# Transformer block with gated and sparse attention, modulation and feed-forward stages

A Trainium2 kernel in Tile, and a series of changes to it. Each change is traced through the code, then its result is given.

The kernel keeps a residual of 8 × 128 features by 512 tokens in the four `xs` tiles and adds branches to it through `add_out`, scaled by a gate column. Most weights stream through `wr`, are split by SC and V (or GP) into a high and a low `F32R` half in `wh` and `wl`, and PE forms most weight products from three matmuls, as in `mm3`. The first two units of each `ffn` use plain products; the rest use seven products of half-size blocks, for which `prep` combines weights on GP and `combine` combines activations. Working tiles share slots by tag: fourteen of "a", four of "e", twenty of "d" in SBUF, and two, four and two PSUM banks of "g", "b" and "c". Generators interleave independent work in the code, and dependencies tracked per tile, together with slot releases, order the engines.

## The inputs

The reference program's inputs, by name, type and shape:

~~~text
x: float32 [1, 512, 1024]
c: float32 [1, 1024]
ctx: float32 [1, 256, 1024]
c_ctx: float32 [1024]
w_mod: float32 [1, 1024, 6144]
b_mod: float32 [1, 6144]
norm1_g: float32 [1, 1024]
w_in: float32 [1, 1024, 3104]
gla_gate_up: float32 [1, 2, 16, 256]
gla_gate_bias: float32 [1, 2, 256]
gla_norm_g: float32 [1, 128]
diff_q_norm_g: float32 [1, 64]
diff_k_norm_g: float32 [1, 64]
diff_lambda_q: float32 [1, 2, 64]
diff_lambda_k: float32 [1, 2, 64]
diff_norm_g: float32 [1, 128]
w_out: float32 [1, 1024, 1024]
norm2_g: float32 [1, 1024]
w_ffn_in: float32 [1, 1024, 5632]
w_ffn_out: float32 [1, 2816, 1024]
c_2: float32 [1, 1024]
positions_2: int32 [1, 512]
w_ada_2: float32 [1, 1024, 9216]
b_ada_2: float32 [1, 9216]
g_ffn1_2: float32 [1, 1024]
w_ffn1_in_2: float32 [1, 1024, 5632]
w_ffn1_down_2: float32 [1, 2816, 1024]
g_mix_2: float32 [1, 1024]
w_in_2: float32 [1, 1024, 3944]
g_cq_2: float32 [1, 384]
w_uq_2: float32 [1, 384, 768]
g_ckv_2: float32 [1, 256]
w_uk_2: float32 [1, 256, 512]
w_uv_2: float32 [1, 256, 512]
rel_bias_2: float32 [32, 8]
w_o_a_2: float32 [1, 512, 1024]
w_o_b_2: float32 [1, 512, 1024]
w_out_2: float32 [1, 1024, 1024]
g_ffn2_2: float32 [1, 1024]
w_ffn2_in_2: float32 [1, 1024, 5632]
w_ffn2_down_2: float32 [1, 2816, 1024]
g_final_2: float32 [1024]
~~~

## The kernel

This version passes the check below. Parts that the changes do not touch are left out, as marked.

~~~python
from contextlib import ExitStack
from itertools import islice
import numpy as np
import concourse.bass as bass
import concourse.tile as tile
from concourse import mybir
from concourse._compat import with_exitstack
F32 = mybir.dt.float32
F32R = mybir.dt.float32r
BF16 = mybir.dt.bfloat16
I32 = mybir.dt.int32
U8 = mybir.dt.uint8
AF = mybir.ActivationFunctionType
ALU = mybir.AluOpType
AX = mybir.AxisListType
NT = 512
NCX = 256
KD = 8
EPS = 1e-6
BIG = 1.0e30
TAKEN = -3.0e38
LEVELS = (64, 32, 16, 8, 4, 2, 1)
GROUPS = ((0, 5), (5, 5), (10, 5), (15, 7))
NHID = 22
NA, NE, ND = 14, 4, 20
PG, PB, PC = 2, 4, 2
def _bucket_steps():
    n_at = list(range(0, 8)) + [8, 12, 16, 23, 32, 46, 64, 91]
    order, steps = [15], [-float(1 << 30)]
    for b in range(14, -1, -1):
        order.append(b)
        steps.append(-(n_at[b + 1] - 1.0))
    for b in range(1, 16):
        order.append(16 + b)
        steps.append(float(n_at[b]))
    return order, steps
def _constants():
    p = np.arange(128)
    cols = {}
    cols["ident"] = np.eye(128)
    perm = np.zeros((128, 128))
    perm[p, p ^ 16] = 1.0
    cols["perm"] = perm
    cols["dmask"] = (np.arange(32)[None, :] == (p % 32)[:, None]) * 1.0
    t = np.arange(NT)
    row, col = (t // 64).astype(np.float32), (t % 64).astype(np.float32)
# ... lines 47 to 50 left out
    tok = lambda a: a.reshape(4, 128, 64).transpose(1, 0, 2).reshape(128, 256)
    cols["cos"] = tok(np.cos(ang.astype(np.float64)))
    cols["sin"] = tok(np.sin(ang.astype(np.float64)) * sgn)
    i, j = np.arange(128)[None, :], np.arange(128)[:, None]
    x = i ^ j
    lv = [((x >= h) & (x < 2 * h)) * 1.0 for h in LEVELS[1:]] + [(x == 0) * 1.0]
    cols["levels"] = np.concatenate(lv, axis=1)
    seg = np.ones((128, NT))
    seg[:, ::128] = 0.0
    cols["seg"] = seg
    freq = (np.float32(10000.0) ** (np.float32(-2.0) * np.arange(16, dtype=np.float32) / np.float32(32))).astype(np.float32)
    cols["freq"] = np.broadcast_to(freq, (128, 16))
    steps = np.zeros(32)
    steps[:31] = _bucket_steps()[1]
    steps[31] = float(1 << 30)
    cols["steps"] = steps[p % 32][:, None]
    cols["q4mask"] = ((np.arange(32) // 8)[None, :] == (p // 32)[:, None]) * 1.0
    cr = np.zeros((128, 128))
    cr[0, :64] = 1.0
    cols["chunkrow"] = cr
    ck = np.zeros((128, 64))
    ck[0] = -BIG
    cols["chunkkey"] = ck
    return {k: np.ascontiguousarray(v, np.float32) for k, v in cols.items()}
_CONST_A = ("ident", "perm", "dmask", "freq", "steps", "q4mask")
def _feat(v):
    v = np.asarray(v)
    v = v.reshape(v.shape[:-1] + (v.shape[-1] // 128, 128))
    return np.moveaxis(v, -1, 0)
def _rows(w, kt):
    w = np.asarray(w)
    m = w.shape[1] // 128
    return np.ascontiguousarray(w.reshape(kt, 128, m, 128).transpose(2, 1, 0, 3)).reshape(m, 128, kt * 128)
def _modw(w):
    w = np.asarray(w)
    n = w.shape[1] // 1024
    return np.ascontiguousarray(w.reshape(8, 128, n, 8, 4, 32).transpose(2, 0, 1, 4, 3, 5)).reshape(n, 8, 128, 1024)
_SMALLS = (
# ... lines 89 to 92 left out
def pack(inp):
# ... lines 94 to 118 left out
    sm["rb"] = np.tile(rb, (4, 1))
    sm["rb_prev"] = np.tile(rp, (4, 1))
# ... lines 121 to 132 left out
    w = g["w_in"][0]
    gq, gk, gv, gr, gd, dq, dk, dv = np.split(w, np.cumsum([256, 256, 512, 512, 32, 512, 512])[:7], axis=1)
    out["w_fm"] = _rows(np.concatenate([gk, gq, gr], axis=1), 8)
    out["w_gd"] = np.ascontiguousarray(np.tile(gd.reshape(8, 128, 32).transpose(1, 0, 2), (1, 1, 4))).reshape(128, 1024)
    def tokw(v, per):
        kt, n = v.shape[0] // 128, v.shape[1]
        return np.ascontiguousarray(v.reshape(kt // per, per, 128, n).transpose(0, 2, 1, 3)).reshape(kt // per, 128, per * n)
# ... lines 140 to 145 left out
    out["gate_up"] = np.ascontiguousarray(gu.reshape(32, 4, 128).transpose(1, 0, 2)).reshape(128, 128)
    out["w_out"] = _rows(g["w_out"][0], 8)
    def ffn(a, b, name):
        t = _rows(a, 8)
        out[name + "_in"] = np.ascontiguousarray(t.reshape(2, NHID, 128, 1024).transpose(1, 2, 0, 3)).reshape(NHID, 128, 2048)
        for i, (k0, n) in enumerate(GROUPS):
            out[f"{name}_out{i}"] = _rows(b[k0 * 128:(k0 + n) * 128], n)
    ffn(g["w_ffn_in"][0], g["w_ffn_out"][0], "f0")
    ffn(g["w_ffn1_in_2"][0], g["w_ffn1_down_2"][0], "f1")
    ffn(g["w_ffn2_in_2"][0], g["w_ffn2_down_2"][0], "f2")
    w = g["w_in_2"][0]
    qa, ka, va, qi, ki, wi, cq, ckv, kr, gl = np.split(w, np.cumsum([512, 64, 64, 512, 64, 8, 384, 256, 32])[:9], axis=1)
    misc = np.concatenate([va, kr, wi, np.zeros((1024, 24), np.float32)], axis=1)
    out["w2"] = _rows(np.concatenate([qi, ki, ki, misc, qa, ka, ka, gl], axis=1), 8)
# ... lines 160 to 168 left out
    return out
@with_exitstack
def kernel_body(ctx: ExitStack, tc: tile.TileContext, A: dict, out: bass.AP, dbg=None):
    nc = tc.nc
    V, SC, PE, GP = nc.vector, nc.scalar, nc.tensor, nc.gpsimd
    const = ctx.enter_context(tc.tile_pool(name="const", bufs=1))
    sp = ctx.enter_context(tc.tile_pool(name="s", bufs=1))
    sq_p = ctx.enter_context(tc.tile_pool(name="sq", bufs=5))
    wr = ctx.enter_context(tc.tile_pool(name="wr", bufs=3))
    wh = ctx.enter_context(tc.tile_pool(name="wh", bufs=8))
    wl = ctx.enter_context(tc.tile_pool(name="wl", bufs=8))
    dram = ctx.enter_context(tc.tile_pool(name="dram", bufs=1, space=bass.MemoryType.DRAM))
    tiny = ctx.enter_context(tc.tile_pool(name="tiny", bufs=10))
    ps_p = ctx.enter_context(tc.tile_pool(name="ps", bufs=1, space=bass.MemoryType.PSUM))
    def S(name, dt=F32):
        return sp.tile([128, 1024], dt, tag="a", name=name, bufs=NA)
    def E(name, dt=F32):
        return sp.tile([128, 1024], dt, tag="e", name=name, bufs=NE)
    def D(name, dt=F32):
        return sp.tile([128, 1024], dt, tag="d", name=name, bufs=ND)
    def SQ(name):
        return sq_p.tile([128, 256], F32, tag="sq", name=name)
    def T(name, n=4, dt=F32):
        t = tiny.tile([128, 16], dt, tag="t", name=name)
        return t[:, :n]
    def M(name, n=8):
        t = tiny.tile([128, 16], F32, tag="m", name=name, bufs=8)
        return t[:, :n]
    def G(name="g"):
        return ps_p.tile([128, 512], F32, tag="g", name=name, bufs=PG)
    def B(name="a"):
        return ps_p.tile([128, 512], F32, tag="b", name=name, bufs=PB)
    def C(name="c"):
        return ps_p.tile([128, 512], F32, tag="c", name=name, bufs=PC)
    def see(name, ap):
        if dbg is not None and name in dbg:
            nc.sync.dma_start(out=dbg[name], in_=ap)
    c3 = const.tile([128, 24], F32, name="c3")
    nc.scalar.dma_start(out=c3, in_=A["c3"])
    widths = {"ident": 128, "perm": 128, "dmask": 32, "freq": 16, "steps": 1, "q4mask": 32}
    ca = const.tile([128, sum(widths.values())], F32, name="ca")
# ... lines 210 to 215 left out
    smalls = const.tile([128, sum(w for _, w in _SMALLS)], F32, name="smalls")
    nc.scalar.dma_start(out=smalls, in_=A["smalls"])
    sm, o = {}, 0
    for n, w in _SMALLS:
        sm[n] = smalls[:, o:o + w]
        o += w
    xs = []
    def x_tiles(src, queue):
        xs[:] = [D(f"x{i}") for i in range(4)]
        for i in range(4):
            queue.dma_start(out=xs[i], in_=src[:, 2 * i:2 * i + 2, :])
    def xk(k):
        return xs[k // 2][:, (k % 2) * 512:(k % 2) * 512 + 512]
# ... lines 229 to 232 left out
    ones = const.tile([128, 128], F32, name="ones")
    V.memset(ones, 1.0)
    csil = const.tile([128, 24], F32, name="csil")
    SC.activation(csil, c3, AF.Silu)
    modx = const.tile([128, 48], F32, name="modx")
    modc = const.tile([128, 16], F32, name="modc")
    mod2 = const.tile([128, 72], F32, name="mod2")
    def mod_raw(src):
        raw = wr.tile([128, 1024], F32, tag="raw", name="raw")
        nc.sync.dma_start(out=raw, in_=src)
        return raw
    def mod_close(ps, dst, bias):
        t = SQ("modt")
        q8 = lambda a: a.rearrange("p (q r) -> p q r", r=32)
        V.tensor_tensor(q8(t), q8(ps), cs["dmask"].unsqueeze(1).to_broadcast([128, 8, 32]), op=ALU.mult)
        r = T("modr", 8)
        V.tensor_reduce(r, q8(t), axis=AX.X, op=ALU.add)
        V.tensor_tensor(dst, r, bias, op=ALU.add)
    def mod_mm(p, lhsT, src, first, last):
        for g in range(4):
            PE.matmul(p[32 * g:32 * g + 32, :256], lhsT=lhsT, rhs=src[:, 256 * g:256 * g + 256],
                      start=first, stop=last, tile_position=(0, 32 * g))
# ... lines 255 to 271 left out
    class Pieces:
        def __init__(self, tiles, width):
            self.tiles, self.width = tiles, width
        def __getitem__(self, key):
            i = key[1].start // self.width
            o = i * self.width
            return self.tiles[i][:, key[1].start - o:key[1].stop - o]
    def split_w(raw, n, eng=None):
        hi = wh.tile([128, 512], F32R, tag="hi", name="hi")
        lo = wl.tile([128, 512], F32R, tag="lo", name="lo")
        SC.copy(hi[:, :n], raw)
        (eng or V).tensor_tensor(lo[:, :n], raw, hi[:, :n].bitcast(F32), op=ALU.subtract)
        return hi, lo
    def load_w(src, n, eng=None, width=512):
        raw = wr.tile([128, 1024], F32, tag="raw", name="raw")
        nc.sync.dma_start(out=raw[:, :n], in_=src)
        ts = [split_w(raw[:, o:min(o + width, n)], min(width, n - o), eng) for o in range(0, n, width)]
        return tuple(Pieces(t, width) for t in zip(*ts))
    def mm3(ps, whi, wlo, xh, xl, first, last):
        PE.matmul(ps, lhsT=whi, rhs=xh, start=first, stop=False)
        PE.matmul(ps, lhsT=whi, rhs=xl, start=False, stop=False)
        PE.matmul(ps, lhsT=wlo, rhs=xh, start=False, stop=last)
    def mul(w, kt, ps, f, ks=None):
        hi, lo = w
        for k in ks or range(kt):
            c = slice(k * 128, k * 128 + 128)
            xh, xl = f(k)
            mm3(ps, hi[:, c], lo[:, c], xh, xl, k == 0, k == kt - 1)
    def half(f, hf):
        return lambda k: tuple(a[:, hf * 256:hf * 256 + 256] for a in f(k))
    def proj(src, kt, jobs, eng=None):
        w = load_w(src, kt * 128, eng)
        for ps, f in jobs:
            mul(w, kt, ps, f)
    def proj_halves(srcs, kt, outs, f):
        ws = [load_w(s, kt * 128) for s in srcs]
        for hf in range(2):
            for k in range(kt):
                c = slice(k * 128, k * 128 + 128)
                xh, xl = f(hf)(k)
                for (hi, lo), ps in zip(ws, outs):
                    mm3(ps[:, hf * 256:hf * 256 + 256], hi[:, c], lo[:, c], xh, xl, k == 0, k == kt - 1)
    def proj_tok(src, kt, per, n, toks):
        us = [load_w(src[u], per * n) for u in range(kt // per)]
        for f, evac in toks:
            ps = G("ptok")
            for k in range(kt):
                xh, xl = f(k)
                hi, lo = us[k // per]
                c = slice((k % per) * n, (k % per) * n + n)
                PE.matmul(ps[:, :n], lhsT=xh, rhs=hi[:, c], start=k == 0, stop=False)
                PE.matmul(ps[:, :n], lhsT=xh, rhs=lo[:, c], start=False, stop=False)
                PE.matmul(ps[:, :n], lhsT=xl, rhs=hi[:, c], start=False, stop=k == kt - 1)
            evac(ps[:, :n])
            yield
    def emit(*gens):
        for g in gens:
            for _ in g:
                pass
    def chain(*gens):
        for g in gens:
            yield from g
    def step(g, n):
        for _ in islice(g, n):
            pass
    def pipeline(units, fill=None, n=0):
        live, units = [], iter(units)
        while True:
# ... lines 340 to 348 left out
            if fill is not None:
                step(fill, n)
    def split(dst_hi, dst_lo, src):
        SC.copy(dst_hi, src)
        V.tensor_tensor(dst_lo, src, dst_hi.bitcast(F32), op=ALU.subtract)
    def rsq(v, n):
        y, t = T("rsy", n), T("rst", n)
        V.tensor_scalar(y.bitcast(I32), v.bitcast(I32), -0.5, 1597463007.0, op0=ALU.mult, op1=ALU.add)
        for _ in range(3):
            V.scalar_tensor_tensor(t, y, -0.5, y, op0=ALU.mult, op1=ALU.mult)
            V.tensor_tensor(t, t, v, op=ALU.mult)
            V.scalar_tensor_tensor(y, t, 1.5, y, op0=ALU.add, op1=ALU.mult)
        return y
    def norm_factor(src, name):
# ... lines 363 to 379 left out
        pr = C("nbc")
        PE.matmul(pr[:, :256], lhsT=ones, rhs=dg, start=True, stop=True)
        return pr[:, :256]
    def modulated(ks, src, r, gs, sh, dst):
        for k in ks:
            hi, lo, *t = dst(k)
            t = t[0] if t else SQ("mt")
            V.scalar_tensor_tensor(t, src(k), gs[:, k:k + 1], r, op0=ALU.mult, op1=ALU.mult)
            SC.activation(hi, t, AF.Identity, bias=sh[:, k:k + 1])
            V.scalar_tensor_tensor(lo, t, sh[:, k:k + 1], hi.bitcast(F32), op0=ALU.add, op1=ALU.subtract)
    def gains(g, scale, name):
        t = const.tile([128, 8], F32, name=name)
        V.scalar_tensor_tensor(t, scale, 1.0, g, op0=ALU.add, op1=ALU.mult)
        return t
    def pair(t):
        return t[:, 0:512], t[:, 512:1024]
    def xh_(hf):
        return lambda k: xk(k)[:, hf * 256:hf * 256 + 256]
    def norm_x(g, scale, sh, name):
        h, gs = [], []
        def go(hf):
            if not h:
                gs.append(gains(g, scale, name))
                h.extend(D(f"h{k}", F32R) for k in range(KD))
            r = norm_factor(xh_(hf), f"r{hf}")
            modulated(range(KD), xh_(hf), r, gs[0], sh, half(lambda k: pair(h[k]), hf))
        return (lambda k: pair(h[k])), go
    def add_out(ps, m, gate, hf=None):
        x = xk(m) if hf is None else xh_(hf)(m)
        V.scalar_tensor_tensor(x, ps, gate[:, m:m + 1], x, op0=ALU.mult, op1=ALU.add)
    def out_gemm(srcs, kt, f2, gate, after, halves=False, fill=0, last=None):
        if not halves:
            ms = range(4 if after is not None else KD)
            two = [(load_w(srcs[m], kt * 128), G("dn")) for m in range(2)]
            for ks in (range(kt - 1), range(kt - 1, kt)):
                for w, ps in two:
                    mul(w, kt, ps, f2(None), ks)
            for m in ms:
                if m < 2:
                    ps = two[m][1]
                else:
                    ps, w = G("dn"), load_w(srcs[m], kt * 128)
                    if m == KD - 1 and last is not None:
                        last()
                    mul(w, kt, ps, f2(None))
                add_out(ps, m, gate)
                if m > 1:
                    for _ in range(fill):
                        bg()
        else:
            ws = [load_w(srcs[m], kt * 128) for m in range(4)]
            pss = [B("dn") for _ in range(4)]
            for hf in range(2):
                for m in range(4):
                    mul(ws[m], kt, pss[m][:, hf * 256:hf * 256 + 256], f2(hf))
            for m in range(4):
                add_out(pss[m], m, gate)
        if after is not None:
            ms = range(4, KD)
            ws = [load_w(srcs[m], kt * 128) for m in ms]
            for hf in range(2):
                for m, w in zip(ms, ws):
                    ps = B("dn")
                    mul(w, kt, ps[:, :256], f2(hf))
                    add_out(ps[:, :256], m, gate, hf)
                after(hf)
    def by_half(f):
        return lambda hf: f if hf is None else half(f, hf)
    background = []
    def bg():
        while background:
            try:
                next(background[0])
                return
            except StopIteration:
                background.pop(0)
    def norm_f(g, scale, sh, name):
        N, tt, misc_ = {}, {}, []
        def go(hf):
            if not misc_:
                misc_.append(gains(g, scale, name))
                dsh = const.tile([128, 4], F32, name=name + "d")
                V.tensor_tensor(dsh, sh[:, 4:8], sh[:, 0:4], op=ALU.subtract)
                misc_.append(dsh)
            for kh in range(2):
                tt[kh, hf] = S(f"tt{kh}{hf}")
                N[kh, hf] = [D(f"hq{kh}{hf}", F32R) for _ in range(2)]
            r = norm_factor(xh_(hf), f"r{hf}")
            def dst(k):
                c = slice((k % 4) * 256, (k % 4) * 256 + 256)
                hi, lo = N[k // 4, hf]
                return hi[:, c], lo[:, c], tt[k // 4, hf][:, c]
            modulated(range(KD), xh_(hf), r, misc_[0], sh, dst)
        def combine():
            dsh = misc_[1]
            c = lambda j: slice(j * 256, j * 256 + 256)
            t11, t12, t21, t22 = tt[0, 0], tt[0, 1], tt[1, 0], tt[1, 1]
            def done(key, t, eng):
                hi, lo = N[key] = [S("hs", F32R) for _ in range(2)]
                SC.copy(hi, t)
                eng.tensor_tensor(lo, t, hi.bitcast(F32), op=ALU.subtract)
            V.tensor_tensor(t11, t12, t11, op=ALU.subtract)
            done("s1", t11, GP)
            for j in range(4):
                V.scalar_tensor_tensor(t12[:, c(j)], t22[:, c(j)], dsh[:, j:j + 1], t12[:, c(j)], op0=ALU.add, op1=ALU.subtract)
            for j in range(4):
                V.scalar_tensor_tensor(t22[:, c(j)], t22[:, c(j)], sh[:, 4 + j:5 + j], t11[:, c(j)], op0=ALU.add, op1=ALU.subtract)
            done("s2", t22, V)
            done("s3", t12, GP)
            for j in range(4):
                V.scalar_tensor_tensor(t21[:, c(j)], t21[:, c(j)], sh[:, 4 + j:5 + j], t22[:, c(j)], op0=ALU.add, op1=ALU.subtract)
            done("s4", t21, V)
        def f(hf):
            def at_(k):
                c = slice((k % 4) * 256, (k % 4) * 256 + 256)
                return tuple(a[:, c] for a in N[k // 4, hf])
            return at_
        return (N, f, combine), go
    def ffn(name, h, gate, after, fill=1, before=None):
        N, f, combine = h
        src = lambda i, x: A[name + "_in"][i][:, x * 1024:x * 1024 + 1024]
        def prep(i):
            a, b, n = S("wga"), S("wup"), S("wsum")
            nc.sync.dma_start(out=b, in_=src(i, 1))
            nc.sync.dma_start(out=a, in_=src(i, 0))
            q0, q1 = slice(0, 512), slice(512, 1024)
            GP.tensor_tensor(n[:, q0], b[:, q0], b[:, q1], op=ALU.add)
            GP.tensor_tensor(n[:, q1], n[:, q0], a[:, q0], op=ALU.subtract)
            GP.tensor_tensor(b[:, q0], a[:, q0], b[:, q0], op=ALU.subtract)
            w = {x: split_w(t, 512) for x, t in (("a11", a[:, q0]), ("a12", a[:, q1]))}
            GP.tensor_tensor(a[:, q0], a[:, q1], n[:, q1], op=ALU.subtract)
            for x, t in (("s1", n[:, q0]), ("s2", n[:, q1]), ("s3", b[:, q0]), ("s4", a[:, q0]), ("a22", b[:, q1])):
                w[x] = split_w(t, 512)
            return w
        def part(ps, w, key):
            (hi, lo), (xh, xl) = w, N[key]
            for k in range(4):
                cw, cx = slice(k * 128, k * 128 + 128), slice(k * 256, k * 256 + 256)
                mm3(ps, hi[:, cw], lo[:, cw], xh[:, cx], xl[:, cx], k == 0, k == 3)
        def seven(w):
            X, Y, W, Z = G("p15"), B("p24"), G("p63"), B("p7")
# ... lines 521 to 524 left out
            part(ps[0], w["a11"], (0, 0))
            SC.copy(c21, ps[0])
            part(ps[1], w["a12"], (1, 0))
            add(c11, c21, ps[1])
            SC.activation(c11, c11, AF.Silu)
            part(ps[2], w["s1"], "s1")
            part(ps[3], w["s2"], "s2")
            add(c21, c21, ps[3])
            add(c12, c21, ps[2])
            part(ps[4], w["s3"], "s3")
            add(c22, c12, ps[4])
            add(c21, c21, ps[4])
            part(ps[5], w["s4"], (1, 1))
            add(c12, c12, ps[5])
            SC.activation(c12, c12, AF.Silu)
            part(ps[6], w["a22"], "s4")
            add(c21, c21, ps[6])
            return close(u, u[:, 0:512], u[:, 512:1024])
        def close(u, g_, up):
            V.tensor_tensor(u[:, 0:512], g_, up, op=ALU.mult)
            hd = D("hid", F32R)
            SC.copy(hd[:, 0:512], u[:, 0:512])
            GP.tensor_tensor(hd[:, 512:1024], u[:, 0:512], hd[:, 0:512].bitcast(F32), op=ALU.subtract)
            return hd
        ps = [(G("gate"), B("up")) for _ in range(2)]
        proj_halves([src(i, x) for i in range(2) for x in range(2)], KD, [p for q in ps for p in q], f)
        ws = {2: prep(2)}
        combine()
        hid, gi = [], 0
        for pgt, pup in ps:
            u = E("u")
            SC.activation(u[:, 0:512], pgt, AF.Silu)
            hid.append(close(u, u[:, 0:512], pup))
        for i in range(2, NHID):
            hid.append(seven(ws.pop(i)))
            k0, n = GROUPS[gi]
            more = lambda: ws.__setitem__(i + 1, prep(i + 1))
            if i + 1 < k0 + n:
                more()
            if i > 4 and i + 1 < k0 + n:
                bg()
            if i + 1 == NHID and before is not None:
                before()
            if i + 1 == k0 + n:
                out_gemm(A[f"{name}_out{gi}"], n, by_half(lambda k: pair(hid[k])), gate, after if i + 1 == NHID else None,
                         fill=fill, last=more)
                hid, gi = [], gi + 1
    gs_c = const.tile([128, 8], F32, name="gs_c")
    gs_1 = const.tile([128, 8], F32, name="gs_1")
    hx = [D(f"hx{k}", F32R) for k in range(KD)]
    hcp = [D(f"hc{k}", F32R) for k in range(4)]
    hx_k = lambda k: pair(hx[k])
    def hc_k(k):
        b = (k % 2) * 512
        return hcp[k // 2][:, b:b + 256], hcp[k // 2][:, b + 256:b + 512]
# ... lines 580 to 585 left out
    for hq in range(2):
# ... lines 587 to 593 left out
        for g in range(4):
            (SC.copy if g % 2 else V.tensor_copy)(row[0:2, g * 256:g * 256 + 256], pm[32 * g:32 * g + 2, 0:256])
        pt = B("mrT")
        for i in range(8):
# ... lines 598 to 600 left out
        p4 = pt[:, 0:16].rearrange("p (v q c) -> p c v q", v=2, c=2)
        for ci, m in ((1, modc), (0, modx[:, 0:16])):
            V.tensor_tensor(v2(m[:, 0:16]), p4[:, ci], v2(sm["b_mod"][:, 0:16]), op=ALU.add)
        for gs, m in ((gs_c, modc), (gs_1, modx)):
            V.scalar_tensor_tensor(gs[:, q4], m[:, 8 + hq * 4:12 + hq * 4], 1.0, sm["norm1_g"][:, q4], op0=ALU.add, op1=ALU.mult)
        ks = range(hq * 4, hq * 4 + 4)
        modulated(ks, ctx_k, fsb[0], gs_c, modc, hc_k)
        for hf in range(2):
            modulated(ks, xh_(hf), fsb[1 + hf], gs_1, modx, half(hx_k, hf))
    gup = S("gup")[:, 0:128]
    nc.scalar.dma_start(out=gup, in_=A["gate_up"])
# ... lines 612 to 616 left out
    mul(w, KD, psx, hx_k)
    SC.copy(gdn[:, 512:768], psc[:, :NCX])
    SC.copy(gdn[:, 0:512], psx)
    seg = S("seg")
    nc.scalar.dma_start(out=seg[:, 0:512], in_=A["const_seg"])
    V.memset(seg[:, 512:768], 1.0)
    nbias = const.tile([128, 4], F32, name="nbias")
# ... lines 624 to 643 left out
    tb = const.tile([128, 8], F32, name="tb")
# ... lines 645 to 666 left out
    def tok_k(t):
        if t < 2:
            return lambda k: tuple(a[:, t * 128:t * 128 + 128] for a in hc_k(k))
        return lambda k: tuple(a[:, (t - 2) * 128:(t - 2) * 128 + 128] for a in hx_k(k))
    def tok_store(dst):
        def put(t):
            return lambda ps: SC.copy(dst[t // 2][:, (t % 2) * 512:(t % 2) * 512 + 512], ps)
        return [(tok_k(t), put(t)) for t in range(6)]
# ... lines 675 to 678 left out
    dec = const.tile([128, 16], F32, name="dec")
# ... lines 680 to 705 left out
    def states():
        st.extend(S(f"st{z}") for z in range(2))
        orders = ([0, 1, 2, 3], [3, 2, 1, 0])
        w = S("kec")
        for p in range(2):
            c = slice(p * 256, p * 256 + 256)
            V.tensor_scalar(w[:, c], cec[:, c], -1.0, cec[:, p * 256 + 255:p * 256 + 256], op0=ALU.mult, op1=ALU.add)
        SC.activation(w[:, 0:512], w[:, 0:512], AF.Exp, scale=-1.0 / 16)
        SC.activation(w[:, 512:1024], cec[:, 512:1024], AF.Exp, scale=-1.0 / 16)
        for z in range(2):
            c = slice(z * 512, z * 512 + 512)
            V.tensor_tensor(w[:, c], gkc[:, 0:512], w[:, c], op=ALU.mult)
        for z in range(2):
            o = orders[z][0]
            state([(lambda p, t=t: w[:, z * 512 + p * 256 + t * 128:z * 512 + p * 256 + t * 128 + 128], vt(t)) for t in range(2)],
                  None, None, st[z][:, o * 256:o * 256 + 256])
            yield
        kx = [S("kf"), S("kb")]
        V.tensor_tensor(c4(kx[0]), cl_b, c4(cf), op=ALU.subtract)
        SC.activation(kx[0], kx[0], AF.Exp, scale=-1.0 / 16)
        SC.activation(kx[1], eb, AF.Exp, scale=-1.0 / 16)
        for z in range(2):
            V.tensor_tensor(kx[z], gk, kx[z], op=ALU.mult)
        for i in range(3):
            for z in range(2):
                ch, nx = orders[z][i], orders[z][i + 1]
                state([(lambda p, ch=ch: kx[z][:, p * 512 + ch * 128:p * 512 + ch * 128 + 128], vt(2 + ch))],
                      st[z][:, ch * 256:ch * 256 + 256],
                      lambda p, ch=ch: dec[:, z * 8 + p * 4 + ch:z * 8 + p * 4 + ch + 1],
                      st[z][:, nx * 256:nx * 256 + 256])
                yield
    lev = const.tile([128, 896], U8, name="lev")
# ... lines 738 to 741 left out
    def block(e, cp, i):
        j, p = divmod(i, 2)
        ch = 2 * cp + j
        return slice(64 * e, 64 * e + 64), slice(p * 512 + ch * 128, p * 512 + ch * 128 + 128), (p, ch)
# ... lines 746 to 779 left out
    def levels():
        for li, h in enumerate(LEVELS + (0,)):
            level(li, h)
            yield
# ... lines 784 to 815 left out
    dng = const.tile([128, 2], F32, name="dng")
# ... lines 817 to 822 left out
    lam = const.tile([128, 4], F32, name="lam")
# ... lines 824 to 861 left out
    def flip(a):
        pt = B("dnT")
        for hd in range(4):
            PE.transpose(pt[:, hd * 128:hd * 128 + 128], a[:, hd * 128:hd * 128 + 128], ident)
        return pt
    rows = lambda c: (slice(64 * c, 64 * c + 64), slice(64 - 64 * c, 128 - 64 * c))
    K2 = [{}, {}]
    def put_k(t):
        def go(ps):
            pt = flip(normed(ps, 1, t, 1.0))
            i = 2 if t < 2 else (t - 2) // 2
            for c in range(2):
                r = rows(c)[0]
                if t % 2 == 0:
                    K2[c][i] = D(f"k2{c}{i}", F32R)
                d = K2[c][i].rearrange("p (h k) -> p h k", h=4)[:, :, (t % 2) * 128:(t % 2) * 128 + 128]
                SC.copy(d[0:64], c4(pt[r]))
                V.tensor_tensor(d[64:128], c4(pt[r]), d[0:64].bitcast(F32), op=ALU.subtract)
        return go
    qn_t = lambda qt: qn[qt // 2][:, (qt % 2) * 512:(qt % 2) * 512 + 512]
    def put_q(t):
        def go(ps):
            if t % 2 == 0:
                qn.append(D("qn"))
            normed(ps, 0, t, 0.125, qn_t(t - 2))
        return go
    def stack_q(qt):
        pt = flip(qn_t(qt))
        Q = [S(f"q2{c}", F32R) for c in range(2)]
        for c in range(2):
            r = rows(c)[0]
            SC.copy(Q[c][0:64, 0:512], pt[r])
            SC.copy(Q[c][64:128, 0:512], pt[r])
            V.tensor_tensor(Q[c][0:64, 512:1024], pt[r], Q[c][0:64, 0:512].bitcast(F32), op=ALU.subtract)
        return Q
# ... lines 897 to 900 left out
    def gr_proj():
        gr.extend(S(f"gr{i}") for i in range(2))
        for m in range(4):
            ps = G()
            proj(A["w_fm"][4 + m], KD, [(ps, hx_k)])
            SC.copy(gr[m // 2][:, (m % 2) * 512:(m % 2) * 512 + 512], ps)
            yield
    def mod_1(v, pool=False):
        return mod_vec(A["w_mod"][v], 0, modx[:, 16 + 8 * v:24 + 8 * v], sm["b_mod"][:, 16 + 8 * v:24 + 8 * v], pool)
    mods = chain(*(mod_1(v, True) for v in range(4)))
    fill = chain(proj_tok(A["w_gv"], KD, 2, 512, tok_store(gv)), proj_tok(A["w_dv"], KD, 2, 512, tok_store(dv)))
    for _ in levels():
        step(fill, 2)
        step(mods, 3)
    emit(fill)
    fill = proj_tok(A["w_dk"], KD, 2, 512, [(tok_k(t), put_k(t)) for t in range(6)])
    for _ in states():
        step(fill, 1)
        step(mods, 1)
    emit(fill, mods)
    fill = chain(proj_tok(A["w_dq"], KD, 2, 512, [(tok_k(t), put_q(t)) for t in range(2, 6)]), gr_proj())
    for _ in outputs():
        step(fill, 2)
    emit(fill)
    gmx, dmx = [{}, {}], [{}, {}]
    def tile_of(ts, q, x):
        if x not in ts[q // 2]:
            ts[q // 2][x] = D("mx", F32R)
        return ts[q // 2][x].rearrange("p (h i) -> p h i", h=4)[:, :, (q % 2) * 128:(q % 2) * 128 + 128]
    Qs, po_, fac_ = {}, {}, {}
    def unit(qt, hd):
        if hd == 0:
            if qt == 0:
                Qs[0] = stack_q(0)
            fac_[qt] = tiny.tile([128, 16], F32, tag="f", name="dfac", bufs=2)
        if hd == 2 and qt < 3:
            Qs[qt + 1] = stack_q(qt + 1)
        Q2, fac = Qs[qt], fac_[qt]
# ... lines 939 to 947 left out
        for c in range(2):
            V.tensor_reduce(mx[:, c:c + 1], sx[c], axis=AX.X, op=ALU.max, negate=True)
        V.tensor_reduce(mx[:, 2:4], sc.rearrange("p (c k) -> p c k", c=2), axis=AX.X, op=ALU.max, negate=True)
        V.tensor_tensor(mx[:, 4:6], mx[:, 0:2], mx[:, 2:4], op=ALU.min)
        es = [E("e0"), E("e1")]
# ... lines 953 to 976 left out
        od = po_[qt]
        SC.copy(od[:, hd * 128:hd * 128 + 128], p1[:, 256:384])
        if hd < 3:
            return
# ... lines 981 to 987 left out
        V.tensor_tensor(y, y, fac[:, 0:4], op=ALU.mult)
        GP.tensor_tensor(c4(od[:, 0:512]), c4(od[:, 0:512]), y.unsqueeze(2).to_broadcast([128, 4, 128]), op=ALU.mult)
        yield
        yield
# ... lines 992 to 997 left out
    def merge():
# ... lines 999 to 1003 left out
        for ch in range(4):
# ... lines 1005 to 1009 left out
            for i in range(2):
                V.scalar_tensor_tensor(c4(t[:, i * 256:i * 256 + 256]), c4(pt[:, i * 256:i * 256 + 256]), dng[:, 1:2],
                                       gr[i].rearrange("p (h i) -> p h i", h=2)[:, :, ch * 128:ch * 128 + 128], op0=ALU.mult, op1=ALU.mult)
            split(tile_of(gmx, ch, 0), tile_of(gmx, ch, 1), c4(t[:, 0:512]))
            yield
    pipeline([unit(qt, hd) for qt in range(4) for hd in range(4)], merge(), 1)
    x_tiles(A["xT"], nc.scalar)
    def mk(hf):
        def f(k):
            ts = gmx if k < 4 else dmx
            return tuple(ts[hf][x][:, (k % 4) * 256:(k % 4) * 256 + 256] for x in range(2))
        return f
    hpi = const.tile([128, 1], F32, name="hpi")
    crow = const.tile([128, 192], BF16, name="crow")
    first = const.tile([128, 2], F32, name="first")
    dl = const.tile([128, 8], F32, name="dl")
    co = const.tile([128, 3, 32], BF16, name="co")
    tabs = {}
    def tables():
        pos_i = S("pos_i", I32)
        with nc.allow_non_contiguous_dma(reason="positions, 2 KB"):
            nc.scalar.dma_start(out=pos_i[:, 0:4], in_=A["pos"].rearrange("o (t p) -> p (o t)", p=128))
# ... lines 1032 to 1047 left out
            rest -= part
        parts.append(rest)
        for i, part in enumerate(parts):
            V.scalar_tensor_tensor(r1, kk, -float(np.float32(part)), ang if i == 0 else r1, op0=ALU.mult, op1=ALU.add)
        V.tensor_scalar(r1, r1, float(np.float32(3.1415925)), -float(np.float32(3.1415925)), op0=ALU.min, op1=ALU.max)
        V.memset(hpi, float(np.pi / 2))
        SC.activation(cb, r1, AF.Abs)
        SC.activation(cb, cb, AF.Sin, scale=-1.0, bias=hpi)
        SC.activation(r1, r1, AF.Sin)
        ctok, rot2 = S("ctok"), D("rot2")
        tabs["rot2"] = rot2
        yield
        for t in range(4):
            d = ctok[:, t * 128:t * 128 + 128].rearrange("p (r f) -> p r f", f=16)
            V.tensor_copy(d, cb[:, t * 16:t * 16 + 16].unsqueeze(1).to_broadcast([128, 8, 16]))
            d = ctok[:, 512 + t * 128:640 + t * 128].rearrange("p (r u f) -> p r u f", u=2, f=16)
            sb = r1[:, t * 16:t * 16 + 16].unsqueeze(1).to_broadcast([128, 4, 16])
            V.tensor_scalar(d[:, :, 0, :], sb, -1.0, None, op0=ALU.mult)
            V.tensor_copy(d[:, :, 1, :], sb)
        for x in range(2):
            pt = C("trT")
            for t in range(4):
                c = slice(x * 512 + t * 128, x * 512 + t * 128 + 128)
                PE.transpose(pt[:, t * 128:t * 128 + 128], ctok[:, c], ident)
            SC.copy(rot2[:, x * 512:x * 512 + 512], pt)
        yield
        ph, pf2 = S("ph", I32), S("pf2")
        V.tensor_single_scalar(ph[:, 128:256], pos_i[:, 128:256], 12, op=ALU.arith_shift_right)
        V.tensor_single_scalar(ph[:, 512:1024], pos_i[:, 512:1024], 12, op=ALU.arith_shift_right)
        V.tensor_single_scalar(pos_i[:, 128:256], pos_i[:, 128:256], 4095, op=ALU.bitwise_and)
        V.tensor_single_scalar(pos_i[:, 512:1024], pos_i[:, 512:1024], 4095, op=ALU.bitwise_and)
        rel = D("rel")
        tabs["rel"] = rel
        V.tensor_copy(first[:, 0:1], ph[:, 512:513])
        V.tensor_copy(first[:, 1:2], pos_i[:, 512:513])
        pj, thr = rel[:, 512:1024], rel[:, 128:256]
        for c in (slice(512, 1024), slice(128, 256)):
            V.tensor_copy(pf2[:, c], ph[:, c])
            V.tensor_copy(rel[:, c], pos_i[:, c])
            V.tensor_scalar(pf2[:, c], pf2[:, c], first[:, 0:1], 4096.0, op0=ALU.subtract, op1=ALU.mult)
            V.scalar_tensor_tensor(rel[:, c], rel[:, c], first[:, 1:2], pf2[:, c], op0=ALU.subtract, op1=ALU.add)
        V.tensor_scalar(thr, thr, cs["steps"], None, op0=ALU.add)
        V.tensor_tensor(dl, sm["rb"], sm["rb_prev"], op=ALU.subtract)
        cw = SQ("cw")
        V.tensor_tensor(cw[:, 0:32].rearrange("p (q h) -> p q h", h=8), dl.unsqueeze(1).to_broadcast([128, 4, 8]),
# ... lines 1093 to 1102 left out
    emit(tables())
    h, go = norm_f(sm["norm2_g"], modx[:, 32:40], modx[:, 24:32], "gs_2")
    out_gemm(A["w_out"], KD, mk, modx[:, 16:24], go, True)
    for v in range(9):
        background.append(mod_vec(A["w_ada"][v], 2, mod2[:, 8 * v:8 * v + 8], sm["b_ada"][:, 8 * v:8 * v + 8]))
    h_, go = norm_f(sm["g_ffn1"], mod2[:, 8:16], mod2[:, 0:8], "gs_3")
    ffn("f0", h, modx[:, 40:48], go)
    gt1, gt2, gt3 = (const.tile([128, 8], F32, name=f"hg{i}") for i in range(3))
    V.tensor_scalar(gt1, mod2[:, 16:24], 0.5, None, op0=ALU.mult)
    h2_k, go = norm_x(sm["g_mix"], mod2[:, 32:40], mod2[:, 24:32], "gs_4")
    def keep():
        for n, cols in (("rot2", ((0, 1024),)), ("rel", ((128, 256), (512, 1024)))):
            t = S(n)
            for a, b in cols:
                nc.scalar.dma_start(out=t[:, a:b], in_=tabs[n][:, a:b])
            tabs[n] = t
    ffn("f1", h_, gt1, go, 2, keep)
    for t, v in ((gt2, 5), (gt3, 8)):
        V.tensor_scalar(t, mod2[:, 8 * v:8 * v + 8], 0.5, None, op0=ALU.mult)
    spill = dram.tile([128, KD, NT], F32, name="spill")
    for i in range(4):
        nc.scalar.dma_start(out=spill[:, 2 * i:2 * i + 2, :], in_=xs[i])
    def stack(ps, scale, hi_ap, lo_ap):
        SC.activation(hi_ap, ps, AF.Copy, scale=scale)
        V.scalar_tensor_tensor(lo_ap, ps, scale, hi_ap.bitcast(F32), op0=ALU.mult, op1=ALU.subtract)
    qi = [S(f"qi{i}", F32R) for i in range(4)]
    pqi = [G() if i < 2 else B() for i in range(4)]
    proj_halves([A["w2"][m] for m in range(4)], KD, pqi, by_half(h2_k))
    for m in range(4):
        for e in range(2):
            a, b = rows(e)
            c = slice(e * 384, e * 384 + 384)
# ... lines 1135 to 1137 left out
    proj(A["w2"][4], KD, [(ps, h2_k)])
    split(ki[:, 0:512], ki[:, 512:1024], ps)
    misc = S("misc")
    ps = G()
    proj(A["w2"][5], KD, [(ps, h2_k)])
    SC.copy(misc[:, 0:512], ps)
    pt = C("mT")
    for t in range(4):
# ... lines 1146 to 1148 left out
    wi = const.tile([128, 32], F32, name="wi")
# ... lines 1150 to 1158 left out
    def select():
        sc1 = S("score")
        score = {1: sc1[:, 0:256], 2: sc1[:, 512:896], 3: selt[:, 0:512]}
        for qt in range(1, 4):
            nk = 128 * (qt + 1)
            w0 = score[qt]
            for hd in range(8):
                ps = C("ix")
                q_ap = qi[hd // 2][:, (hd % 2) * 384 + (qt - 1) * 128:(hd % 2) * 384 + qt * 128]
                PE.matmul(ps[:, :nk], lhsT=q_ap, rhs=ki[:, 0:nk], start=True, stop=False)
                PE.matmul(ps[:, :nk], lhsT=q_ap, rhs=ki[:, 512:512 + nk], start=False, stop=True)
                t = E("rl")
                SC.activation(t[:, :nk], ps[:, :nk], AF.Relu)
# ... lines 1172 to 1189 left out
    def rotate(src, rws, dst):
        ps = C("rt")
        PE.matmul(ps, lhsT=cs["perm"], rhs=src, start=True, stop=True)
        t = E("rtt")
        V.tensor_tensor(t[rws, 0:512], ps[rws], rot2[rws, 512:1024], op=ALU.mult)
        V.tensor_tensor(t[rws, 512:1024], src[rws], rot2[rws, 0:512], op=ALU.mult)
        V.tensor_tensor(dst, t[rws, 0:512], t[rws, 512:1024], op=ALU.add)
# ... lines 1197 to 1232 left out
    def lat_proj(src, kt, f2):
        w = load_w(src, kt * 128)
        ps = G("lp")
        for hf in range(2):
            mul(w, kt, ps[:, hf * 256:hf * 256 + 256], f2(hf))
        return ps
# ... lines 1239 to 1292 left out
    def gates():
        for m in range(KD):
            sigs[m] = S("sig")
            for z in range(2):
                ps = G("gl")
                proj(A["w2"][11 + 8 * z + m], KD, [(ps, h2_k)], GP if m < 4 else None)
                SC.activation(sigs[m][:, z * 512:z * 512 + 512], ps, AF.Tanh, scale=0.5)
                yield
# ... lines 1301 to 1349 left out
    def mix_fill():
        some = islice(gate, 6)
        for i in range(19):
            step(pick, 2)
            if i % 3 == 2:
                step(some, 1)
            yield
# ... lines 1357 to 1433 left out
    def final(hf):
        r = norm_factor(xh_(hf), "rf")
        for k in range(KD):
            t = SQ("yo")
            V.scalar_tensor_tensor(t, xh_(hf)(k), sm["g_final"][:, k:k + 1], r, op0=ALU.mult, op1=ALU.mult)
            nc.sync.dma_start(out=out[k][:, hf * 256:hf * 256 + 256], in_=t)
    ffn("f2", h, gt3, final)
def kernel(**inputs):
# ... lines 1442 to 1445 left out
    aps = {k[3:-5]: nc.dram_tensor(k, v.shape, mybir.dt.from_np(v.dtype), kind="ExternalInput").ap() for k, v in arrays.items()}
    out = nc.dram_tensor("out_0_dram", (KD, 128, NT), F32, kind="ExternalOutput").ap()
# ... lines 1448 to 1453 left out
~~~

## The check

Each version is built for the chip and then run in the instruction-level simulator with its race detector on. The run must end, and the outputs must be finite and agree with the reference within bounds. A version can fail by a data race (a PSUM bank conflict among them), a semaphore race, a deadlock, NaN or inf, wrong values, a read of memory that it has not written, or a refusal by the build. The simulator fills memory that was never written with NaN and refuses most reads of bytes that still belong to an earlier tile. Tile gives a tile its slot at its first write; tiles of one tag take their slots in the order in which the code first writes them, while other ready work may be reordered; a deadlock over slots is found when the kernel is built.

## Change 1, to the kernel above

~~~diff
--- before.py
+++ after.py
@@ -543,8 +543,7 @@
         def close(u, g_, up):
             V.tensor_tensor(u[:, 0:512], g_, up, op=ALU.mult)
             hd = D("hid", F32R)
-            SC.copy(hd[:, 0:512], u[:, 0:512])
-            GP.tensor_tensor(hd[:, 512:1024], u[:, 0:512], hd[:, 0:512].bitcast(F32), op=ALU.subtract)
+            split(hd[:, 0:512], hd[:, 512:1024], u[:, 0:512])
             return hd
         ps = [(G("gate"), B("up")) for _ in range(2)]
         proj_halves([src(i, x) for i in range(2) for x in range(2)], KD, [p for q in ps for p in q], f)
@@ -1054,7 +1053,7 @@
         SC.activation(cb, r1, AF.Abs)
         SC.activation(cb, cb, AF.Sin, scale=-1.0, bias=hpi)
         SC.activation(r1, r1, AF.Sin)
-        ctok, rot2 = S("ctok"), D("rot2")
+        ctok, rot2 = S("ctok"), S("rot2")
         tabs["rot2"] = rot2
         yield
         for t in range(4):
@@ -1076,7 +1075,7 @@
         V.tensor_single_scalar(ph[:, 512:1024], pos_i[:, 512:1024], 12, op=ALU.arith_shift_right)
         V.tensor_single_scalar(pos_i[:, 128:256], pos_i[:, 128:256], 4095, op=ALU.bitwise_and)
         V.tensor_single_scalar(pos_i[:, 512:1024], pos_i[:, 512:1024], 4095, op=ALU.bitwise_and)
-        rel = D("rel")
+        rel = S("rel")
         tabs["rel"] = rel
         V.tensor_copy(first[:, 0:1], ph[:, 512:513])
         V.tensor_copy(first[:, 1:2], pos_i[:, 512:513])
~~~

The change makes close call split, moving the low-half subtraction from GP to V, and takes rot2 and rel from tag "a" instead of tag "d". Two things are to be checked: whether the fourteen slots of tag "a" hold rot2 and rel beside the tiles of norm_f, combine and prep until keep has copied them, and whether split writes both halves of hd before out_gemm reads them.

Through both `ffn` calls `rot2` and `rel` hold two "a" slots. `norm_f` adds four `tt` tiles and `prep(2)`, called ahead of `combine()`, three: 9. In `combine`, `done` writes two `hs` tiles per key, so s1 makes 11 and s2 makes 13. `t11` is last read in computing `t22`, ahead of `done("s2", t22, V)`, so s3 gives 13 - 1 + 2 = 14. `t12` ends with s3 and `t22` with the sum into `t21`, so s4 gives 14 - 2 + 2 = 14.

After that 2 + 3 + 8 = 13 remain, and each later `prep` takes the free slot and slots whose tiles `split_w` has read out. At `keep`, eight `hs` tiles, two old and two new tables make 12. The fourteen slots hold them.

`split` issues `SC.copy(dst_hi, src)`, then V's subtraction, which reads `dst_hi.bitcast(F32)`. `pair(hid[k])` hands both halves to `mm3` later in the code, so the tracked read-after-write dependencies make PE wait for SC and V. Both halves are complete when `out_gemm` reads them.

Verdict: it passes the check.

Result: the version passed the check.

## Change 2, to the kernel above

~~~diff
--- before.py
+++ after.py
@@ -20,7 +20,7 @@
 BIG = 1.0e30
 TAKEN = -3.0e38
 LEVELS = (64, 32, 16, 8, 4, 2, 1)
-GROUPS = ((0, 5), (5, 5), (10, 5), (15, 7))
+GROUPS = ((0, 6), (6, 5), (11, 4), (15, 7))
 NHID = 22
 NA, NE, ND = 14, 4, 20
 PG, PB, PC = 2, 4, 2
@@ -175,8 +175,8 @@
     sp = ctx.enter_context(tc.tile_pool(name="s", bufs=1))
     sq_p = ctx.enter_context(tc.tile_pool(name="sq", bufs=5))
     wr = ctx.enter_context(tc.tile_pool(name="wr", bufs=3))
-    wh = ctx.enter_context(tc.tile_pool(name="wh", bufs=8))
-    wl = ctx.enter_context(tc.tile_pool(name="wl", bufs=8))
+    wh = ctx.enter_context(tc.tile_pool(name="wh", bufs=4))
+    wl = ctx.enter_context(tc.tile_pool(name="wl", bufs=4))
     dram = ctx.enter_context(tc.tile_pool(name="dram", bufs=1, space=bass.MemoryType.DRAM))
     tiny = ctx.enter_context(tc.tile_pool(name="tiny", bufs=10))
     ps_p = ctx.enter_context(tc.tile_pool(name="ps", bufs=1, space=bass.MemoryType.PSUM))
~~~

The change regroups the hidden tiles in GROUPS as 6, 5, 4 and 7, and cuts the wh and wl pools from eight buffers to four. Two things are to be checked: whether four slots each of hi and lo cover all the weight pieces that proj_halves and out_gemm hold at once, and whether tag "d" has room for six hid tiles in the first group.

In `ffn`, `proj_halves` lists four loads of 1024 columns, and `load_w` cuts each into two 512-wide pieces; `out_gemm` with `halves=True` lists four such loads for `w_out`. Each collects eight hi pieces against four slots. In "d", the first group needs four `xs`, the six `hq` that `seven` reads, six `hid`, `rot2`, `rel` and the background's `macc`: 19, so that tag has room.

An earlier caller decides. `proj_tok(A["w_gv"], KD, 2, 512, tok_store(gv))` runs among the `levels` steps. Its four loads of 2 × 512 columns make eight pieces in `us`, and each of six tokens reads all eight. The pieces of `us[0]` and `us[1]` fill the four `wh` slots, and the first piece of `us[2]` waits.

A piece is free only after the sixth token has read it. Tokens 0 and 1 hold both "g" slots with their `ptok` banks, and each needs `us[2]` at k = 4 before `evac`. Token 2 waits for a "g" slot, so it cannot read `us[0]`. `us[2]` waits for tokens 2 to 5, they wait for tokens 0 and 1, and those wait for `us[2]`: the circle is closed.

Verdict: it deadlocks.

Result: the version deadlocked.

~~~text
DeadlockException: Deadlock detected!
Tile hi_903 (needed by I-905, InstTensorCopy from kernel.py::282) is waiting for a slot of tag 'hi' (without tag= or offset=, a tile's tag is its name) of pool 'wh' (bufs=4); all of that tag's slots are held by hi_883, hi_887, hi_893, hi_897.
Tile ptok_1019 (needed by I-1020, InstMatmult from kernel.py::322) is waiting for a slot of tag 'g' of pool 'ps' (bufs=2); all of that tag's slots are held by ptok_921, ptok_947.
Tile raw_1235 (needed by I-1236, InstDMACopy from kernel.py::287) is waiting for a slot of tag 'raw' (without tag= or offset=, a tile's tag is its name) of pool 'wr' (bufs=3); all of that tag's slots are held by raw_1225, raw_901, raw_911.
If the tiles on a line above must be live at the same time, raise bufs= for their tag or give some of them another tag.
[cut]
~~~

## Change 3, on top of change 1

~~~diff
--- before.py
+++ after.py
@@ -423,9 +423,8 @@
                         last()
                     mul(w, kt, ps, f2(None))
                 add_out(ps, m, gate)
-                if m > 1:
-                    for _ in range(fill):
-                        bg()
+                for _ in range(fill):
+                    bg()
         else:
             ws = [load_w(srcs[m], kt * 128) for m in range(4)]
             pss = [B("dn") for _ in range(4)]
@@ -474,28 +473,27 @@
             dsh = misc_[1]
             c = lambda j: slice(j * 256, j * 256 + 256)
             t11, t12, t21, t22 = tt[0, 0], tt[0, 1], tt[1, 0], tt[1, 1]
-            def done(key, t, eng):
+            def done(key, t):
                 hi, lo = N[key] = [S("hs", F32R) for _ in range(2)]
-                SC.copy(hi, t)
-                eng.tensor_tensor(lo, t, hi.bitcast(F32), op=ALU.subtract)
+                split(hi, lo, t)
             V.tensor_tensor(t11, t12, t11, op=ALU.subtract)
-            done("s1", t11, GP)
+            done("s1", t11)
             for j in range(4):
                 V.scalar_tensor_tensor(t12[:, c(j)], t22[:, c(j)], dsh[:, j:j + 1], t12[:, c(j)], op0=ALU.add, op1=ALU.subtract)
             for j in range(4):
                 V.scalar_tensor_tensor(t22[:, c(j)], t22[:, c(j)], sh[:, 4 + j:5 + j], t11[:, c(j)], op0=ALU.add, op1=ALU.subtract)
-            done("s2", t22, V)
-            done("s3", t12, GP)
+            done("s2", t22)
+            done("s3", t12)
             for j in range(4):
                 V.scalar_tensor_tensor(t21[:, c(j)], t21[:, c(j)], sh[:, 4 + j:5 + j], t22[:, c(j)], op0=ALU.add, op1=ALU.subtract)
-            done("s4", t21, V)
+            done("s4", t21)
         def f(hf):
             def at_(k):
                 c = slice((k % 4) * 256, (k % 4) * 256 + 256)
                 return tuple(a[:, c] for a in N[k // 4, hf])
             return at_
         return (N, f, combine), go
-    def ffn(name, h, gate, after, fill=1, before=None):
+    def ffn(name, h, gate, after):
         N, f, combine = h
         src = lambda i, x: A[name + "_in"][i][:, x * 1024:x * 1024 + 1024]
         def prep(i):
@@ -560,13 +558,11 @@
             more = lambda: ws.__setitem__(i + 1, prep(i + 1))
             if i + 1 < k0 + n:
                 more()
-            if i > 4 and i + 1 < k0 + n:
+            if i > 4:
                 bg()
-            if i + 1 == NHID and before is not None:
-                before()
             if i + 1 == k0 + n:
                 out_gemm(A[f"{name}_out{gi}"], n, by_half(lambda k: pair(hid[k])), gate, after if i + 1 == NHID else None,
-                         fill=fill, last=more)
+                         fill=1, last=more)
                 hid, gi = [], gi + 1
     gs_c = const.tile([128, 8], F32, name="gs_c")
     gs_1 = const.tile([128, 8], F32, name="gs_1")
@@ -1109,13 +1105,7 @@
     gt1, gt2, gt3 = (const.tile([128, 8], F32, name=f"hg{i}") for i in range(3))
     V.tensor_scalar(gt1, mod2[:, 16:24], 0.5, None, op0=ALU.mult)
     h2_k, go = norm_x(sm["g_mix"], mod2[:, 32:40], mod2[:, 24:32], "gs_4")
-    def keep():
-        for n, cols in (("rot2", ((0, 1024),)), ("rel", ((128, 256), (512, 1024)))):
-            t = S(n)
-            for a, b in cols:
-                nc.scalar.dma_start(out=t[:, a:b], in_=tabs[n][:, a:b])
-            tabs[n] = t
-    ffn("f1", h_, gt1, go, 2, keep)
+    ffn("f1", h_, gt1, go)
     for t, v in ((gt2, 5), (gt3, 8)):
         V.tensor_scalar(t, mod2[:, 8 * v:8 * v + 8], 0.5, None, op0=ALU.mult)
     spill = dram.tile([128, KD, NT], F32, name="spill")
~~~

The change calls bg at more points, moves all of combine's low-half subtractions to V, fixes fill at 1, and removes keep so that rot2 and rel stay in their first tiles. Two things are to be checked: whether background has written each mod2 column before norm_f, norm_x or a gate reads it, and whether tag "a" can hold rot2 and rel through both ffn calls and afterwards.

In the version it starts from, each `ffn` calls `bg` at i = 5..8, 10..13 and 15..20, which is 14 times, and `out_gemm` adds `fill` calls at 3 × 6 + 2 = 20 values of m. That is 34 in f0 and 14 + 40 = 54 in f1, 88 together. Now i = 5..21 gives 17 and every m gives 3 × 8 + 4 = 28, so each `ffn` makes 45. `norm_f` and `gt1` read `mod2` behind 45 calls instead of 34; `norm_x`, `gt2` and `gt3` read behind 90 instead of 88. Every column is written at least as early.

Tag "a" holds `rot2`, `rel`, four `tt` and three `prep` tiles: 9. The `hs` pairs raise this to 11 and 13; with `t11` released s3 gives 14, and with `t12` and `t22` released s4 gives 14 again. `split` reads each `tt` tile at the same points as the old `done`. After f1 the two originals occupy as many slots as the two copies of `keep` did.

Verdict: it passes the check.

Result: the version passed the check.

## Change 4, to the kernel above

~~~diff
--- before.py
+++ after.py
@@ -543,8 +543,7 @@
         def close(u, g_, up):
             V.tensor_tensor(u[:, 0:512], g_, up, op=ALU.mult)
             hd = D("hid", F32R)
-            SC.copy(hd[:, 0:512], u[:, 0:512])
-            GP.tensor_tensor(hd[:, 512:1024], u[:, 0:512], hd[:, 0:512].bitcast(F32), op=ALU.subtract)
+            split(hd[:, 0:512], hd[:, 512:1024], u[:, 0:512])
             return hd
         ps = [(G("gate"), B("up")) for _ in range(2)]
         proj_halves([src(i, x) for i in range(2) for x in range(2)], KD, [p for q in ps for p in q], f)
~~~

The change replaces close's explicit copy and GP subtraction with a call to split, so that V computes the low half of hd. Two things are to be checked: whether the low half is still u minus the rounded high half, taken after SC.copy has written it, and whether the added work in V's order leaves the slots of u and hd free to be released as seven proceeds.

The old pair copied `u[:, 0:512]` into `hd[:, 0:512]` and subtracted `hd[:, 0:512].bitcast(F32)` from `u[:, 0:512]`. `split` receives the same ranges as `dst_hi`, `dst_lo` and `src` and issues `SC.copy(dst_hi, src)`, then `V.tensor_tensor(dst_lo, src, dst_hi.bitcast(F32), op=ALU.subtract)`. `hd` is `F32R`, so V reads back what SC stored, and that read is a tracked dependency on SC. The low half is still u minus the rounded high half.

On V the product into `u` comes ahead of this subtraction; the Trainium skill's page "PSUM — Partial Sum Buffer" calls V's queue strict FIFO. The subtraction waits for `SC.copy`, which needs the product already ahead on V, the SC work ahead of it and the slot of `hd`. In the group of seven, "d" holds four `xs`, seven `hid`, `rot2`, `rel`, the six `hq` tiles that `seven` reads and, in f0, the background's `macc`: at most 20 of 20. So nothing behind the subtraction is needed by it; `u` is released after it, and `hd` after the matmuls of `out_gemm`.

Verdict: it passes the check.

Result: the version passed the check.

## Change 5, on top of change 1

~~~diff
--- before.py
+++ after.py
@@ -543,7 +543,8 @@
         def close(u, g_, up):
             V.tensor_tensor(u[:, 0:512], g_, up, op=ALU.mult)
             hd = D("hid", F32R)
-            split(hd[:, 0:512], hd[:, 512:1024], u[:, 0:512])
+            SC.copy(hd[:, 0:512], u[:, 0:512])
+            GP.tensor_tensor(hd[:, 512:1024], u[:, 0:512], hd[:, 0:512].bitcast(F32), op=ALU.subtract)
             return hd
         ps = [(G("gate"), B("up")) for _ in range(2)]
         proj_halves([src(i, x) for i in range(2) for x in range(2)], KD, [p for q in ps for p in q], f)
~~~

The change returns close to an explicit SC.copy and a GP subtraction, while rot2 and rel remain in tag "a". Two things are to be checked: whether the GP subtraction reads the high half of hd after SC.copy and finishes before out_gemm reads the low half, and whether tag "a" holds rot2 and rel beside the tiles of combine and prep until keep has copied them.

In `close`, V multiplies `g_` and `up` into `u[:, 0:512]`, `SC.copy` writes `hd[:, 0:512]` from it, and GP subtracts `hd[:, 0:512].bitcast(F32)`. Where `up` is a PSUM bank, as `pup` is, only V reads it; GP takes `u` and `hd`, as it must, since the Trainium skill's page "PSUM — Partial Sum Buffer" bars GpSimd from PSUM. GP's read of the high half is a tracked dependency on SC, and `mm3` reads the low half through `pair(hid[k])` later in the code, so PE waits for GP. GP's next work, `prep(i + 1)`, waits for DMAs, for tiles that the splits of `prep(i)` release ahead of `seven(i)`, and for the splits of `a` by SC and V before it overwrites `a[:, q0]`, so it does not wait on itself.

In tag "a", `rot2`, `rel`, four `tt` and three `prep` tiles make 9. The `hs` pairs make 11 and 13. `t11` is released before s3, giving 14; `t12` and `t22` before s4, giving 14 again. At `keep`, eight `hs`, two old and two new tiles make 12. The slots suffice until the copies are made.

Verdict: it passes the check.

Result: the version passed the check.
